# A change to a kernel

A Trainium2 kernel in raw Bass. Each change is traced through the code before it is run; then its result is given, and at the end why.

## The inputs

From the reference program:

~~~python
D_MODEL = 1024
BATCH = 1
SEQ = 1024
DEPTH = 1
DEC_BATCH = 1
DEC_SEQ = 32
PAST_LEN = 1024
CHUNK = 64
SSM_WIDTH = D_MODEL // 2
SSM_GROUP_CH = 16
SSM_GROUPS = SSM_WIDTH // SSM_GROUP_CH
SSM_STATE = 64
POOL_WIDTH = D_MODEL // 2
POOL_WINDOWS = (2, 4, 8, 16)
POOL_GROUPS = len(POOL_WINDOWS)
POOL_GROUP_CH = POOL_WIDTH // POOL_GROUPS
POOL_OUT_CH = D_MODEL // POOL_GROUPS
POOL_HIST = max(POOL_WINDOWS) - 1
IN_WIDTH = SSM_WIDTH + POOL_WIDTH + 2 * D_MODEL
D_FF = -(-8 * D_MODEL // (3 * 256)) * 256
RMS_EPS = 1e-6
A_RE_MAX = -1e-4
kernel_name = "s5_pool_gated_hybrid_stream_step"
~~~

The reference program's inputs, by name, type and shape:

~~~text
x_prompt: float32 [1, 1024, 1024]
x_sample: float32 [1, 32, 1024]
state_ssm_re: float32 [1, 1, 32, 64]
state_ssm_im: float32 [1, 1, 32, 64]
state_pool: float32 [1, 1, 15, 512]
g_mix: float32 [1, 1024]
w_in: float32 [1, 1024, 3072]
ssm_a_re: float32 [1, 32, 64]
ssm_a_im: float32 [1, 32, 64]
ssm_log_dt: float32 [1, 32]
ssm_b_re: float32 [1, 32, 64, 16]
ssm_b_im: float32 [1, 32, 64, 16]
ssm_c_re: float32 [1, 32, 16, 64]
ssm_c_im: float32 [1, 32, 16, 64]
ssm_d: float32 [1, 32, 16]
w_glu_a: float32 [1, 512, 1024]
w_glu_b: float32 [1, 512, 1024]
pool_w: float32 [1, 4, 128, 256]
pool_scale: float32 [1, 1024]
w_out: float32 [1, 1024, 1024]
g_ffn: float32 [1, 1024]
w_ffn_gate: float32 [1, 1024, 2816]
w_ffn_up: float32 [1, 1024, 2816]
w_ffn_down: float32 [1, 2816, 1024]
g_final: float32 [1024]
~~~

## The kernel

This version passes the check below. Parts that the changes do not touch are left out, as marked.

~~~python
from contextlib import ExitStack
import numpy as np
import concourse.bass as bass
from concourse import mybir
from concourse.alu_op_type import AluOpType as ALU
F32 = mybir.dt.float32
F32R = mybir.dt.float32r
I32 = mybir.dt.int32
ACT = mybir.ActivationFunctionType
ds = bass.ds
P = 128
D = 1024
SEQ, DEC = 1024, 32
T = SEQ + DEC
KD = D // P
BLK = T // 3
TT = -(-T // P)
W_SSM = W_POOL = D // 2
KS = W_SSM // P
G, H, NS = 32, 16, 64
PAIRS = G // 2
L = 8
NC = T // L
NCP = SEQ // L
NCG = NC + 1
SLOTS = NCG + 1
SEG, STEPS = 8, NCP // 8
WINDOWS = (2, 4, 8, 16)
HIST = 15
FF = 2816
FCH = FF // P // 2
EPS = 1e-6
# ... lines 33 to 38 stand in the diff
MAGIC = 12582912.0
S_GATE, T_GATE = 4, 4
S_POOL, T_POOL = 12, 12
# ... lines 42 to 45 left out
S_TAIL, T_TAIL = 102, 168
T_LAST = T_TAIL + 4
CHUNKS = ((0, 384), (384, 384), (768, 288))
def hybrid_layer(nc, t_in, t_out):
    ctx = ExitStack()
    with ctx:
        def sb(name, shape, dt=F32, stack=ctx):
            return stack.enter_context(nc.sbuf_tensor(name, shape, dt))
        def overlay(*tensors):
            with ExitStack() as stack:
                return [sb(n, s, d, stack) for n, s, d in tensors]
# ... lines 57 to 59 left out
        ones = sb("ones", [P, P])
        inv_count = sb("inv_count", [P, 4, 16])
        gains = sb("gains", [P, 4, KD])
# ... lines 63 to 65 left out
        rstd_row = sb("rstd_row", [P, T])
        ss = sb("ss", [P, 4, TT])
# ... lines 68 to 73 left out
        zeros = sb("zeros", [P, 16])
# ... lines 75 to 79 left out
        U, S, TO, CA, W, UT, pl_hi, pl_lo, gate_t = overlay(
# ... lines 81 to 89 left out
        _, WT = overlay(("pad1", [P, G * NCG], F32), ("WT", [P, 2, PAIRS, P], F32))
        q_space = G * NCG + 2 * PAIRS * SLOTS
        _, tmp_a, _, tmp_b = overlay(("pad2", [P, q_space], F32), ("tmp_a", [P, PAIRS * 9 * H], F32),
# ... lines 93 to 95 left out
        w_at = q_space + G * P + 2 * PAIRS * 9 * H
        _, x_t = overlay(("pad17", [P, w_at], F32), ("x_t", [P, XT_SLOTS, D], F32))
        diag, rstd_u = overlay(("diag", [P, TT, P], F32), ("rstd_u", [P, L, NCG], F32))
        _, gate0 = overlay(("pad24", [P, q_space + PAIRS * 9 * H], F32), ("gate0", [P, T], F32))
        _, gate1 = overlay(("pad25", [P, w_at + PAIRS * 9 * H], F32), ("gate1", [P, T], F32))
        _, gate_s = overlay(("pad26", [P, ut_at], F32), ("gate_s", [P, 2, T], F32))
        _, UP, sum_a, sum_b = overlay(("pad5", [P, ut_at], F32), ("UP", [P, T + 2 * HIST], F32),
                                      ("sum_a", [P, T + 2 * HIST], F32), ("sum_b", [P, T + 2 * HIST], F32))
        pl_at = ut_at + KS * L * NCG
        _, b_raw, prm, CT, BD = overlay(
            ("pad6", [P, pl_at], F32), ("b_raw", [P, 2, PAIRS, H], F32), ("prm", [P, 3, PAIRS], F32),
            ("CT", [P, 2, PAIRS, H], F32), ("BD", [P, 2, PAIRS, 2 * H], F32))
        _, BB, PW, pt, skip_k, K_sb = overlay(
            ("pad18", [P, pl_at + 2 * T], F32), ("BB", [P, 2, PAIRS, H], F32), ("PW", [P, 2, L + 1, PAIRS], F32),
            ("pt", [P, 30, PAIRS], F32), ("skip_k", [2 * H, PAIRS * H], F32), ("K_sb", [2 * H, PAIRS, P], F32))
        _, CA_st = overlay(("pad7", [P, w_at], F32), ("CA_st", [P, G, P], F32))
        _, S_st = overlay(("pad19", [P, w_at - 2 * PAIRS * 9 * H], F32), ("S_st", [P, G, NCG], F32))
        n_fill = 6 * (SEG - 1) * (STEPS - 1)
# ... lines 114 to 121 stand in the diff
                                   ("sig_s", [P, 2, T], F32))
        hT, _, hg_hi, hg_lo, sq, sq_sum = overlay(
            ("hT", [P, KD, T], F32), ("pad14", [P, q_space - KD * T], F32),
            ("hg_hi", [P, KD, T], F32R), ("hg_lo", [P, KD, T], F32R), ("sq", [P, 2, T], F32), ("sq_sum", [P, T], F32))
        sq_five = sq[:, :, :].rearrange("p a t -> p (a t)")[:, 0:5 * 384].rearrange("p (j c) -> p j c", j=5)
        base.close()
        f_hi, f_lo, f_g, f_s, f_u, f_h = overlay(
            ("f_hi", [P, 2, T], F32R), ("f_lo", [P, 2, T], F32R), ("f_g", [P, T], F32), ("f_s", [P, T], F32),
            ("f_u", [P, T], F32), ("f_h", [P, T], F32))
# ... lines 131 to 136 stand in the diff
        A3, B3 = bank_a[:, :, 0:BLK], bank_b[:, :, 0:BLK]
        def gate_at(n):
            return (gate0, gate1)[n][:, :] if n < 2 else gate_s[:, n % 2, :]
        def at_tile(buf, n):
            return buf[:, n, :] if isinstance(n, int) else buf[:, ds(n, 1), :].rearrange("p a t -> p (a t)")
        def last_bank(i):
            c = CHUNKS[i // KD][1]
            return (bank_a if i % 6 < 3 else bank_b)[:, i % 3, 0:c]
        def chunk(buf, i):
            c0, c = CHUNKS[i // KD]
            return buf[:, i % KD, c0:c0 + c]
        def sq_slot(i):
            b, n = i // KD, i % KD
            j = n - 3 if n > 5 else (5 * b + n - 1) % 3
            return sq_five[:, j, 0:CHUNKS[b][1]]
        def sq_adds(b):
            return KD - 1 + 5 * b
# ... lines 154 to 159 left out
        x_in = [sem(f"x_in{i}") for i in range(TT)]
        stage_in = [sem("stage_in0"), sem("stage_in1")]
        hi_ready, lo_ready = sem("hi_ready"), sem("lo_ready")
        tile_done, evac_done = sem("tile_done"), sem("evac_done")
        ones_ready, dve_step = sem("ones_ready"), sem("dve_step")
        x_squared, x_hi_ready, x_lo_ready = sem("x_squared"), sem("x_hi_ready"), sem("x_lo_ready")
        ms_ready, root_ready, diag_ready, row_ready, row_used = (
            sem("ms_ready"), sem("root_ready"), sem("diag_ready"), sem("row_ready"), sem("row_used"))
# ... lines 168 to 171 left out
        to_zero, k_ready, to_in = sem("to_zero"), sem("k_ready"), sem("to_in")
        ut_out, u_in = sem("ut_out"), sem("u_in")
# ... lines 174 to 179 left out
        y_out_dram, yt_in = sem("y_out_dram"), [sem(f"yt_in{n}") for n in range(KS)]
        y_sq, y_arg, y_sig, y_val, y_hi_ready, y_lo_ready = (
            sem("y_sq"), sem("y_arg"), sem("y_sig"), sem("y_val"), sem("y_hi_ready"), sem("y_lo_ready"))
# ... lines 183 to 185 left out
        ss_turned, hg_hi_ready, hg_lo_ready, sq_ready, sq_used = (
            sem("ss_turned"), sem("hg_hi_ready"), sem("hg_lo_ready"), sem("sq_ready"), sem("sq_used"))
        fs_ready, fh_ready, f_hi_ready, f_lo_ready = (
            sem("fs_ready"), sem("fh_ready"), sem("f_hi_ready"), sem("f_lo_ready"))
        y_scaled, y_stored = sem("y_scaled"), sem("y_stored")
# ... lines 191 to 206 left out
        def tok(tt):
            return min(P, T - tt * P)
        def slab3(slot):
            return stage[:, slot, :].rearrange("p (k n) -> p k n", n=P)
        def spill_mp(sp, g):
            for r in range(2):
                n = 2 * g + r
                sp.wait_ge(evac_done, T_POOL + 5 * g + 4 + r)
# ... lines 215 to 217 left out
        def _(sp):
            def slab(s, slot, pieces):
                if not (isinstance(s, int) and s < 2):
                    sp.wait_ge(lo_ready, s - 1)
                for i, (dst, src) in enumerate(pieces):
                    sp.dma_start(dst, src).then_inc(stage_in[slot], 16)
            def load_xs(k):
                sp.dma_start(xs[:, k, :], xT[k * P:(k + 1) * P, :]).then_inc(xs_in[k], 16)
            def load_x(tt):
                src = x_p[tt * P:(tt + 1) * P, :] if tt < SEQ // P else x_s
                if tt >= XT_SLOTS:
                    sp.wait_ge(x_squared, tt - XT_SLOTS + 1)
                sp.dma_start(x_t[0:tok(tt), tt % XT_SLOTS, :], src).then_inc(x_in[tt], 16)
            sp.dma_start(gains[:], t_in["p_gains"]).then_inc(gains_in, 16)
# ... lines 232 to 252 left out
            for tt in range(XT_SLOTS, TT):
                load_x(tt)
            def gate_slab(n):
                c0 = 2 * W_SSM + n * P
                slab(S_GATE + n, n % 2, [(slab3(n % 2), w_in[:, :, c0:c0 + P])])
            def spill_gate(n):
                sp.wait_ge(gs_sig, n + 1)
                sp.dma_start(gate_dram[n * P:(n + 1) * P, :], gate_at(n)).then_inc(gate_out[n % 2], 16)
            for n in range(4):
# ... lines 262 to 284 stand in the diff
                slab(S_POOL + 4 * g + i, i % 2, [(slab3(i % 2), w_in[:, :, c0:c0 + P])])
            def pool_w_slab(g):
                slab(S_POOL + 4 * g + 3, 1, [(stage[:, 1, 0:2 * P], pool_w[g])])
# ... lines 288 to 291 left out
            for g in range(4):
# ... lines 293 to 304 left out
                if g == 2:
# ... lines 306 to 309 left out
                    sp.wait_ge(y_out_dram, 16 * L)
                    for n in range(KS):
                        sp.dma_start(YT[:, n], y_dram[n * P:(n + 1) * P]).then_inc(yt_in[n], 16)
# ... lines 313 to 329 left out
            for n in range(KD):
                slab(S_OUT + n, n % 2, [(slab3(n % 2), w_o[:, :, n * P:(n + 1) * P])])
                if n == 1:
                    sp.wait_ge(tile_done, T_OUT)
                    for k in range(KD):
                        sp.dma_start(hT[:, k, :], xT[k * P:(k + 1) * P, :]).then_inc(xt_in[k], 16)
# ... lines 336 to 361 left out
        def _(pe):
            def tile(t, banks, slot, terms, hi, lo, ready=None, halfway=None):
                if not (isinstance(t, int) and t < 2):
                    pe.wait_ge(evac_done, t - 1)
                for i, (col, k) in enumerate(terms):
# ... lines 367 to 370 left out
                    for b in range(3):
                        for step, (w, x) in enumerate(((w_hi, hi), (w_hi, lo), (w_lo, hi))):
                            mm = pe.matmul(banks[:, b, 0:BLK], w[:, slot, col:col + P],
# ... lines 374 to 377 left out
            def rstd_rows(n, scaled, tail):
                pe.wait_ge(diag_ready, n)
                for tt in range(TT):
                    out = aux[:, tt // 4, (tt % 4) * P:(tt % 4 + 1) * P] if tt < 8 else tail
                    mm = pe.matmul(out, ones[0:tok(tt), :], scaled[0:tok(tt), tt, 0:tok(tt)], start=True, stop=True)
                mm.then_inc(row_ready, 1)
            def pair_pass(k, n, w, x, first, last):
                banks = bank_b if n else bank_a
                for b in range(3):
                    mm = pe.matmul(banks[:, b, 0:BLK], w[:, n, k * P:(k + 1) * P], x[:, k, b * BLK:(b + 1) * BLK],
# ... lines 388 to 400 left out
            for n in range(2):
                pe.wait_ge(lo_ready, n + 1)
                for k in range(KD):
                    mm = pair_pass(k, n, w_lo, x_hi, False, k == KD - 1)
# ... lines 405 to 410 left out
            def turn_k():
                pe.wait_ge(ca_ready, 1)
                pe.wait_ge(row_used, 1)
                for q in range(4):
                    if q >= 2:
                        pe.wait_ge(k_evac, q - 1)
                    for i in range(4):
                        for comp in range(2):
                            mm = pe.matmul(aux[0:2 * H, q % 2, i * P:(i + 1) * P], BD[:, comp, 4 * q + i, :],
                                           CA[:, comp, 4 * q + i, 0:P], start=(comp == 0), stop=(comp == 1))
                    mm.then_inc(k_turn, 1)
            def turn_w():
                pe.wait_ge(wt_ready, 1)
                pe.wait_ge(k_evac, 4)
                for r in range(8):
                    if r >= 2:
                        pe.wait_ge(w_evac, r - 1)
                    for i in range(4):
                        mm = pe.transpose(aux[:, r % 2, i * P:(i + 1) * P], WT[:, r // 4, 4 * (r % 4) + i, :], ident[:, :])
                    mm.then_inc(w_turn, 1)
# ... lines 431 to 444 left out
            def turn_v():
                pe.wait_ge(u_in, 16 * L)
                pe.wait_ge(w_evac, 8)
                for pr in range(PAIRS):
                    if pr >= 2:
                        pe.wait_ge(v_evac, pr - 1)
                    for comp in range(2):
                        for g2 in range(2):
                            mm = pe.matmul(aux[64 * g2:64 * g2 + 64, (pr + 1) % 2, comp * NCG:(comp + 1) * NCG],
                                           W[:, comp, pr, 64 * g2:64 * g2 + 64], U[:, 2 * pr + g2, :], start=True, stop=True)
                    mm.then_inc(v_turn, 1)
            def turn_y():
# ... lines 457 to 459 left out
                pe.wait_ge(to_in, 32 * L)
                for r in range(12):
                    g2, prs = r % 2, range(3 * (r // 2), min(3 * (r // 2) + 3, PAIRS))
                    if r >= 2:
                        pe.wait_ge(y_evac, r - 1)
                    for i, pr in enumerate(prs):
                        out = aux[:, g2, i * NCG:(i + 1) * NCG]
                        pe.matmul(out, TO[:, 2 * pr + g2, :], U[:, 2 * pr + g2, :], start=True, stop=False)
                        mm = pe.matmul(out, CA_st[:, 2 * pr + g2, :], S_st[:, 2 * pr + g2, :], start=False, stop=True)
                    mm.then_inc(y_turn, 1)
            for n in range(KD):
                pe.wait_ge(lo_ready, S_GATE + 1 + n)
# ... lines 472 to 482 stand in the diff
                if g == 1:
                    turn_y()
            pe.wait_ge(y_lo_ready, KS)
            with pe.Fori(0, 4) as m:
                for r in range(2):
                    pe.wait_ge(lo_ready, 2 * m + (S_GLU + 1 + r))
                    tile(4 * m + (T_GLU + 2 * r), bank_a, r, [(k * P, k) for k in range(KS)], y_hi, y_lo)
                    tile(4 * m + (T_GLU + 2 * r + 1), bank_b, r, [((KS + k) * P, k) for k in range(KS)], y_hi, y_lo)
            def sum_squares(n):
                pe.wait_ge(sq_used, (KD - 1) * n)
                pe.matmul(aux[:, 0, 0:TT], ones[:, :], zeros[:, 0:TT], start=True, stop=False, skip_group_check=True)
                for tt in range(TT):
                    mm = pe.matmul(aux[0:tok(tt), 0, tt:tt + 1], sq_sum[:, tt * P:tt * P + tok(tt)], ones[:, 0:1],
                                   start=False, stop=False, skip_group_check=True)
                mm.then_inc(ss_turned, 1)
# ... lines 498 to 533 left out
            def last_down(i, f):
                (c0, c), n, out = CHUNKS[i // KD], i % KD, last_bank(i)
                hi, lo = (f2_hi, f2_lo) if f else (f_hi, f_lo)
                wh, wl = (w_hi, w_lo) if f else (w2_hi, w2_lo)
                for r in range(2):
                    col = r * 4 * P + (n % 4) * P
                    for step, (w, x) in enumerate(((wh, hi), (wh, lo), (wl, hi))):
                        mm = pe.matmul(out, w[:, n // 4, col:col + P], x[:, r, c0:c0 + c],
                                       start=(f == 0 and r == 0 and step == 0), stop=(f == 1 and r == 1 and step == 2))
# ... lines 543 to 554 stand in the diff
                    pe.wait_ge(lo_ready, S_TAIL + 5 + i // 4)
                pe.wait_ge(evac_done, T_TAIL + 3 + i // 3)
                last_down(i, 0)
            pe.wait_ge(f_lo_ready, 2 * FCH)
            for i in range(3 * KD):
                if i >= 6:
                    pe.wait_ge(evac_done, T_LAST + i - 5)
                    last_down(i, 0)
                if i in (0, 4):
                    pe.wait_ge(lo_ready, S_TAIL + 7 + i // 4)
# ... lines 565 to 571 stand in the diff
                act.wait_ge(stage_in[slot], landed)
                if done is not None:
                    act.wait_ge(tile_done, done)
                act.activation(to[:, slot, 0:cols], stage[:, slot, 0:cols], ACT.Copy).then_inc(hi_ready, 1)
            def landed(s):
                return 16 * (s // 2 + 1) + (64 if s >= S_OUT else 16 * ((s - S_GLU) // 2 + 1) if s >= S_GLU else 0)
            def half(s, h):
                act.wait_ge((second_in if h else stage_in)[s], 16)
                cols = slice(h * SLAB // 2, (h + 1) * SLAB // 2)
                act.activation(w_hi[:, s, cols], stage[:, s, cols], ACT.Copy).then_inc(hi_ready if h else first_half, 1)
            def take_hi(k):
                act.wait_ge(xs_in[k], 16)
                act.activation(x_hi[:, k, :], xs[:, k, :], ACT.Copy, scale=gains[:, 0, k:k + 1]).then_inc(x_hi_ready, 1)
            def square(tt):
                act.wait_ge(x_in[tt], 16)
                row = x_t[0:tok(tt), tt % XT_SLOTS, :]
                act.activation(row, row, ACT.Square, accum_out=ss[0:tok(tt), 0, tt:tt + 1]).then_inc(x_squared, 1)
            def raw_u(n):
# ... lines 590 to 596 left out
                ins.then_inc(evac_done, 1)
# ... lines 598 to 621 left out
            def root(n):
                act.wait_ge(ms_ready, n)
                act.activation(ss[:, 1, :], ss[:, 0, :], ACT.Sqrt).then_inc(root_ready, 1)
            split(4, 0, landed(4), 3)
            raw_u(2)
            root(1)
            split(5, 1, landed(5), 4)
            act.wait_ge(row_ready, 1)
            raw_u(3)
            def gate(n):
                act.wait_ge(evac_done, T_GATE + n + 1)
                act.activation(gate_at(n), gate_at(n), ACT.Sigmoid).then_inc(gs_sig, 1)
            def split_gate(n):
                split(S_GATE + n, n % 2, landed(S_GATE + n), T_GATE + n - 1)
# ... lines 636 to 654 stand in the diff
                    act.activation(W[:, r // 4, 4 * (r % 4):4 * (r % 4) + 4, :],
                                   aux[:, r % 2, :].rearrange("p (i c) -> p i c", i=4), ACT.Copy).then_inc(w_evac, 1)
            def sigmoid_p(g, r):
                act.wait_ge(evac_done, 5 * g + T_POOL + 2 + r)
# ... lines 659 to 676 stand in the diff
                    act.wait_ge(s_ready, comp + 1)
                    for g2 in range(2):
                        act.activation(S_st[64 * comp:64 * comp + 64, g2:G:2, :], S[64 * g2:64 * g2 + 64, comp, :, 0:NCG],
                                       ACT.Copy).then_inc(s_stacked, 1)
                act.activation(out_state.rearrange("p s c q -> p c q s"), S[:, :, :, NCP:NCG + 1:NCG - NCP],
                               ACT.Copy).then_inc(st_evac, 1)
            def take_y():
                for r in range(12):
                    g2, n = r % 2, min(3, PAIRS - 3 * (r // 2))
# ... lines 686 to 700 stand in the diff
                split(n + (S_GLU + 2), r, count, None)
                act.wait_ge(merged_ready, n + 1)
                act.activation(at_tile(x_hi, n), at_tile(merged, n), ACT.Copy).then_inc(m_hi_ready, 1)
# ... lines 704 to 727 stand in the diff
            for n in (6, 7):
                glu(n, n % 2, landed(S_OUT + n - 6))
            def squares(n, i0, src):
                if n >= 3:
                    act.wait_ge(sq_used, i0 + n - 2)
                act.activation(sq[:, n % 2, :] if n else sq_sum[:, :], src, ACT.Square).then_inc(sq_ready, 1)
            for n in range(KD):
                split(S_OUT + n + 2, n % 2, landed(S_OUT + n + 2), T_OUT + n + 1)
                act.wait_ge(evac_done, T_OUT + n + 1)
                act.activation(hg_hi[:, n, :], hT[:, n, :], ACT.Copy, scale=gains[:, 1, n:n + 1]).then_inc(hg_hi_ready, 1)
                squares(n, 0, hT[:, n, :])
            def sig_f(t_gate):
                act.wait_ge(evac_done, t_gate + 1)
                act.activation(f_s[:, :], f_g[:, :], ACT.Sigmoid).then_inc(fs_ready, 1)
            def hi_f(r, count, to=f_hi):
                act.wait_ge(fh_ready, count)
                act.activation(to[:, r, :], f_h[:, :], ACT.Copy).then_inc(f_hi_ready, 1)
# ... lines 745 to 753 left out
            with act.Fori(1, FCH - 1) as c:
# ... lines 755 to 764 left out
                split(s0 + 7, 1, l0 + 48, t0 + 12)
                hi_f(1, 2 * c + 2)
            split(S_TAIL + 2, 0, landed(S_TAIL + 2), T_TAIL + 1)
            sig_f(T_TAIL)
            split(S_TAIL + 3, 1, landed(S_TAIL + 3), T_TAIL + 2)
            hi_f(0, 2 * FCH - 1, f2_hi)
            split(S_TAIL + 4, 0, landed(S_TAIL + 4), None, to=w2_hi)
            sig_f(T_TAIL + 2)
            split(S_TAIL + 5, 1, landed(S_TAIL + 5), None, to=w2_hi)
            split(S_TAIL + 6, 0, landed(S_TAIL + 6), T_TAIL + 3)
# ... lines 775 to 785 stand in the diff
                        act.wait_ge(ss_turned, 1 + b)
# ... lines 787 to 793 stand in the diff
        def _(pool):
            def lo(s, slot, cols=SLAB, hi=w_hi, to=w_lo):
                pool.wait_ge(hi_ready, s + 1)
                pool.tensor_tensor(to[:, slot, 0:cols], stage[:, slot, 0:cols], hi[:, slot, 0:cols],
# ... lines 798 to 802 left out
            pool.memset(TO[:, :, :], 0.0).then_inc(to_zero, 1)
# ... lines 804 to 808 left out
            for n in range(KD):
                lo(S_OUT + n + 2, n % 2)
                if n:
                    pool.wait_ge(sq_ready, n + 1)
                    if n >= 2:
                        pool.wait_ge(sq_used, n - 1)
                    pool.tensor_tensor(sq_sum[:, :], sq_sum[:, :], sq[:, n % 2, :], ALU.add).then_inc(sq_used, 1)
# ... lines 816 to 822 left out
            for b, (c0, c) in enumerate(CHUNKS):
                for n in range(1, 6):
                    pool.wait_ge(sq_ready, KD * (b + 1) + n + 1)
                    pool.wait_ge(sq_used, sq_adds(b) + n - 1)
                    pool.tensor_tensor(sq_sum[:, c0:c0 + c], sq_sum[:, c0:c0 + c], sq_slot(KD * b + n),
                                       ALU.add).then_inc(sq_used, 1)
        @block.vector
        def _(dve):
            steps = [0]
            def then(ins):
                steps[0] += 1
                ins.then_inc(dve_step, 1)
                dve.wait_ge(dve_step, steps[0])
            def tt_(out, a, b, op):
                return dve.tensor_tensor(out, a, b, op)
            MUL, ADD, SUB = ALU.mult, ALU.add, ALU.subtract
            dve.memset(zeros[:, :], 0.0)
            dve.memset(ss[:, :, :], 1.0)
            dve.memset(ones[:, :], 1.0).then_inc(ones_ready, 1)
            dve.wait_ge(gains_in, 16)
            for k in range(KD):
                dve.wait_ge(xs_in[k], 16)
# ... lines 845 to 852 stand in the diff
                then(tt_(ss[:, 3, c], ss[:, 2, c], ss[:, 2, c], MUL))
                then(tt_(ss[:, 3, c], ss[:, 3, c], ss[:, 0, c], MUL))
                then(dve.tensor_scalar(ss[:, 3, c], ss[:, 3, c], -0.5, 1.5, MUL, ADD))
                then(tt_(ss[:, 2, c], ss[:, 2, c], ss[:, 3, c], MUL))
                tt_(scaled[:, :, :], ident[:, :].unsqueeze(1).to_broadcast([P, w, P]),
                    ss[:, 2, c].unsqueeze(2).to_broadcast([P, w, P]), MUL).then_inc(diag_ready, 1)
            def take_rows(n, tail):
                dve.wait_ge(row_ready, n)
                dve.tensor_copy(rstd_row[:, 0:SEQ], aux[:, :, :].rearrange("p b c -> p (b c)"))
                if n == 1:
                    dve.wait_ge(evac_done, 4)
                dve.tensor_copy(rstd_row[:, SEQ:T], tail[:, 2, 384:384 + DEC]).then_inc(row_used, 1)
# ... lines 865 to 886 left out
            def scale_u(n):
                dve.wait_ge(evac_done, n + 1)
# ... lines 889 to 947 left out
            def scale_all_u():
# ... lines 949 to 955 left out
                dve.wait_ge(u_scaled, KS)
            def gate(n):
                dve.wait_ge(tile_done, T_GATE + n + 1)
                if n >= 2:
                    dve.wait_ge(gate_out[n % 2], 16 * (n // 2))
                tt_(b3(gate_at(n)), bank3(T_GATE + n), b3(rstd_row[:, :]), MUL).then_inc(evac_done, 1)
            def bank3(t):
                return B3 if t % 2 else A3
            def take_pool(g):
# ... lines 965 to 978 left out
                tt_(UP[:, 2 * HIST + SEQ:], banks[:, 2, BLK - DEC:BLK], rstd_row[:, SEQ:], MUL).then_inc(evac_done, 1)
                dve.wait_ge(evac_done, t0 + 1)
                src, dst = UP, sum_a
                for k in range(g + 1):
# ... lines 983 to 985 left out
                    src, dst = dst, (sum_b if dst is sum_a else sum_a)
# ... lines 987 to 990 left out
                tt_(dst[:, 0:16], head[:, :], UP[:, HIST:HIST + 16], SUB).then_inc(pooled_ready, 1)
                dve.wait_ge(pooled_hi, g + 1)
                tt_(pl_lo[:, :], dst[:, 0:T], pl_hi[:, :], SUB).then_inc(pooled_lo, 1)
            big = [P, PAIRS, L + 1, H]
# ... lines 995 to 998 left out
            ca = [CA[:, c].rearrange("p q (k h) -> p q k h", h=H) for c in range(2)]
            tt_(big_of(tmp_a), ct[0], pw[0], MUL)
# ... lines 1001 to 1006 stand in the diff
                                     SUB).then_inc(ca_ready, 1)
            mid = [P, PAIRS, L, H]
            def mid_of(t):
                return t[:, 0:PAIRS * L * H].rearrange("p (q k h) -> p q k h", q=PAIRS, h=H)
# ... lines 1011 to 1025 stand in the diff
            skip = skip_k[:, :].rearrange("h (q c) -> h q c", q=PAIRS)
# ... lines 1027 to 1034 stand in the diff
            then(dve.tensor_scalar(neg_a[:, 1, :], a8pow[:, 1, STEPS - 1, :], -1.0, None, MUL))
            gate(3)
            def mark(ins):
# ... lines 1038 to 1063 left out
            def scan_ends(s0, s1):
                for s in range(s0, s1):
                    advance(both[:, :, :, s, STEPS - 1], both[:, :, :, s - 1, STEPS - 1], STEPS - 1)
# ... lines 1067 to 1069 left out
            def scan_fill(c):
                for q0, w in ((0, 6), (6, 5), (11, 5)):
# ... lines 1072 to 1081 left out
                    then(tt_(sc_a[:, 0:n], sc_a[:, 0:n], sc_b[:, 0:n], SUB if c == 0 else ADD))
                    if q0 == 11:
                        tt_(dst, dst, u1, ADD).then_inc(s_ready, 1)
                        dve.wait_ge(s_ready, c + 1)
                    else:
                        then(tt_(dst, dst, u1, ADD))
            def scan_start():
                dve.wait_ge(v_evac, PAIRS)
# ... lines 1090 to 1121 stand in the diff
                if g:
                    dve.wait_ge(mp_out[r], 16 * g)
                tt_(b3(gate_t[:, r, :]), bank3(t), b3(rstd_row[:, :]), MUL).then_inc(evac_done, 1)
            def pool_last(g, r):
                t = 5 * g + T_POOL + 3 + r
                dve.wait_ge(gp_sig, 2 * g + r + 1)
                dve.wait_ge(tile_done, t + 1)
                dve.scalar_tensor_tensor(b3(gate_t[:, r, :]), bank3(t), gains[:, 3, 2 * g + r:2 * g + r + 1],
                                         b3(gate_t[:, r, :]), MUL, MUL).then_inc(evac_done, 1)
            for g in range(4):
# ... lines 1132 to 1149 stand in the diff
                    dve.wait_ge(merged_ready, n)
                dve.wait_ge(gate_in[r], m * 16 + 16)
                tt_(b3(glu_a[:, :]), A3, b3(sig_s[:, r, :]), MUL).then_inc(evac_done, 1)
                dve.wait_ge(evac_done, n * 2 + (T_GLU + 1))
                dve.wait_ge(b_sig, n + 1)
                tt_(glu_a[:, :], glu_a[:, :], glu_b[:, :], MUL).then_inc(evac_done, 1)
                dve.wait_ge(evac_done, n * 2 + (T_GLU + 2))
                dve.wait_ge(mp_in[r], m * 16 + 16)
                tt_(at_tile(merged, n), glu_a[:, :], pool_t[:, r, :], ADD).then_inc(merged_ready, 1)
                dve.wait_ge(m_hi_ready, n + 1)
                tt_(at_tile(x_lo, n), at_tile(merged, n), at_tile(x_hi, n), SUB).then_inc(m_lo_ready, 1)
# ... lines 1161 to 1165 left out
            for n in range(KD):
                dve.wait_ge(tile_done, T_OUT + n + 1)
                dve.wait_ge(xt_in[n], 16)
                tt_(b3(hT[:, n, :]), B3 if n % 2 else A3, b3(hT[:, n, :]), ADD).then_inc(evac_done, 1)
                dve.wait_ge(hg_hi_ready, n + 1)
                dve.scalar_tensor_tensor(hg_lo[:, n, :], hT[:, n, :], gains[:, 1, n:n + 1], hg_hi[:, n, :], MUL,
                                         SUB).then_inc(hg_lo_ready, 1)
# ... lines 1173 to 1175 left out
            def hidden(r, t_gate, t_up, n, step):
                dve.wait_ge(tile_done, t_gate + 1)
                tt_(b3(f_g[:, :]), A3, b3(rstd_row[:, :]), MUL).then_inc(evac_done, 1)
                dve.wait_ge(evac_done, t_gate + 1)
                dve.wait_ge(fs_ready, n + 1)
                tt_(f_g[:, :], f_g[:, :], f_s[:, :], MUL).then_inc(dve_step, 1)
                dve.wait_ge(tile_done, t_up + 1)
                tt_(b3(f_u[:, :]), B3, b3(rstd_row[:, :]), MUL).then_inc(evac_done, 1)
                dve.wait_ge(dve_step, step)
                dve.wait_ge(evac_done, t_up + 1)
                tt_(f_h[:, :], f_g[:, :], f_u[:, :], MUL).then_inc(fh_ready, 1)
            def hidden_lo(r, n, hi=f_hi, lo=f_lo):
                dve.wait_ge(f_hi_ready, n + 1)
                tt_(lo[:, r, :], f_h[:, :], hi[:, r, :], SUB).then_inc(f_lo_ready, 1)
            def add_down(t0, n):
                dve.wait_ge(tile_done, t0 + n + 1)
                tt_(b3(hT[:, n, :]), B3 if n % 2 else A3, b3(hT[:, n, :]), ADD).then_inc(evac_done, 1)
            def add_last(i):
# ... lines 1194 to 1213 stand in the diff
                hidden_lo(r, r)
            with dve.Fori(1, FCH - 1) as c:
                t0 = 12 * c + (T_LOOP - 12)
# ... lines 1217 to 1225 left out
            hidden(1, T_TAIL + 2, T_TAIL + 3, last + 1, base_step + last + 2)
            steps[0] = base_step + 2 * FCH
            hidden_lo(1, last + 1, f2_hi, f2_lo)
# ... lines 1229 to 1238 stand in the diff
                scale_last(2 * KD + n)
INPUTS = ["x_prompt", "x_sample", "state_ssm_re", "state_ssm_im", "state_pool", "g_mix", "w_in", "ssm_a_re", "ssm_a_im",
          "ssm_log_dt", "ssm_b_re", "ssm_b_im", "ssm_c_re", "ssm_c_im", "ssm_d", "w_glu_a", "w_glu_b", "pool_w",
          "pool_scale", "w_out", "g_ffn", "w_ffn_gate", "w_ffn_up", "w_ffn_down", "g_final"]
OUTPUTS = {"y": (D, T), "states": (P, 2, 2, PAIRS), "pool": (P, 2, 4, HIST)}
# ... lines 1244 to 1275 left out
~~~

## The check

Each version is built for the chip and then run in the instruction-level simulator with its race detector on. The run must end, and the outputs must be finite and agree with the reference within bounds. A version can fail by a data race, a semaphore race, a deadlock, NaN or inf, wrong values, a read of memory that it has not written, or a refusal by the build. The simulator fills memory that was never written with NaN and refuses most reads of bytes that still belong to an earlier tile.

## Change 1, to the kernel above

~~~diff
--- before.py
+++ after.py
@@ -33,6 +33,7 @@
 XT_SLOTS = 4
 SLAB = 8 * P
 GELU_C = 2.0 * 0.7978845608028654
+GELU_S = 0.044715 ** 0.5
 TWO_PI = (6.28125, 0.0019350051879882812, 3.019916050561733e-07)
 LN2 = (0.693359375, -2.12194440e-4)
 EXP_POLY = [1.0 / 5040, 1.0 / 720, 1.0 / 120, 1.0 / 24, 1.0 / 6, 0.5, 1.0]
@@ -114,8 +115,8 @@
         _, sc_a, sc_b = overlay(("pad20", [P, pl_at + 4 * T], F32), ("sc_a", [P, n_fill], F32), ("sc_b", [P, n_fill], F32))
         y_hi, y_lo = overlay(("y_hi", [P, KS, T], F32R), ("y_lo", [P, KS, T], F32R))
         _, YT = overlay(("pad9", [P, q_space], F32), ("YT", [P, KS, L, NCG], F32))
-        _, ge_a, ge_b, ge_c = overlay(("pad10", [P, w_at], F32), ("ge_a", [P, L * NCG], F32),
-                                      ("ge_b", [P, L * NCG], F32), ("ge_c", [P, T], F32))
+        _, ge_a, ge_b, ge_c = overlay(("pad10", [P, q_space + KS * L * NCG], F32), ("ge_a", [P, 2, L * NCG], F32),
+                                      ("ge_b", [P, 2, L * NCG], F32), ("ge_c", [P, 2, T], F32))
         _, merged = overlay(("pad11", [P, q_space], F32), ("merged", [P, KD, T], F32))
         _, glu_a, glu_b = overlay(("pad12", [P, w_at], F32), ("glu_a", [P, T], F32), ("glu_b", [P, T], F32))
         _, pool_t, sig_s = overlay(("pad13", [P, ut_at], F32), ("pool_t", [P, 2, T], F32),
@@ -131,6 +132,7 @@
         _, f2_hi, f2_lo = overlay(("pad15", [P, 8 * T], F32), ("f2_hi", [P, 2, T], F32R), ("f2_lo", [P, 2, T], F32R))
         _, w2_hi, w2_lo = overlay(("pad22", [P, 12 * T], F32), ("w2_hi", [P, 2, SLAB], F32R), ("w2_lo", [P, 2, SLAB], F32R))
         (diag2,) = overlay(("diag2", [P, TT, P], F32))
+        _, diag3 = overlay(("pad23", [P, 4 * T], F32), ("diag3", [P, 3, P], F32))
         bank_a = ctx.enter_context(nc.psum_tensor("bank_a", [P, 3, 512], F32))
         bank_b = ctx.enter_context(nc.psum_tensor("bank_b", [P, 3, 512], F32))
         aux = ctx.enter_context(nc.psum_tensor("aux", [P, 2, 512], F32))
@@ -262,23 +264,30 @@
                 gate_slab(n)
             sp.wait_ge(u_scaled, KS)
             sp.dma_start(u_dram.rearrange("(n p) j c -> p n j c", p=P), UT[:, :, :, :]).then_inc(ut_out, 16)
+            spill_gate(0)
+            gate_slab(4)
             sp.wait_ge(ut_out, 16)
             for i in range(L):
                 sp.dma_start(U[16 * i:16 * i + 16, :, :],
                              u_dram[:, L - 1 - i, :].rearrange("(g h) c -> h g c", h=H)).then_inc(u_in, 16)
-            spill_gate(0)
-            gate_slab(4)
             spill_gate(1)
             gate_slab(5)
             spill_gate(2)
+            sp.wait_ge(k_ready, 1)
+            sp.wait_ge(to_zero, 1)
+            for i in range(L):
+                j = L - 1 - i
+                for g2 in range(2):
+                    sp.dma_start(TO[16 * i:16 * i + 16, g2:G:2, 16 * j:P],
+                                 K_sb[16 * g2:16 * g2 + 16, :, 0:P - 16 * j]).then_inc(to_in, 16)
             gate_slab(6)
             spill_gate(3)
+            gate_slab(7)
             sp.wait_ge(v_turn, PAIRS)
             for comp in range(2):
                 for g2 in range(2):
                     sp.dma_start(CA_st[64 * comp:64 * comp + 64, g2:G:2, :],
                                  CA[64 * g2:64 * g2 + 64, comp, :, H:9 * H]).then_inc(ca_stacked, 16)
-            gate_slab(7)
             spill_gate(4)
             def pool_slab(g, i):
                 c0 = W_SSM + g * P if i == 0 else 2 * W_SSM + D + (2 * g + i - 1) * P
@@ -472,11 +481,11 @@
                 if n == 1:
                     pe.wait_ge(row_used, 1)
                 tile(T_GATE + n, bank_b if n % 2 else bank_a, n % 2, ALL, x_hi, x_lo)
-                if n == 1:
+                if n == 2:
                     turn_k()
-                if n == 2:
+                if n == 3:
                     turn_w()
-                if n == 3:
+                if n == 4:
                     turn_v()
             for g in range(4):
                 pool_group(g)
@@ -543,12 +552,26 @@
                 return mm
             def chunk_squares(b):
                 c0, c = CHUNKS[b]
-                pe.wait_ge(sq_used, sq_adds(b + 1))
-                pe.matmul(aux[:, b % 2, 0:c], ones[:, :], sq_sum[:, c0:c0 + c], start=True, stop=False)
-                for n in (6, 7):
-                    pe.wait_ge(sq_ready, KD * (b + 1) + n + 1)
-                    mm = pe.matmul(aux[:, b % 2, 0:c], ones[:, :], sq_slot(KD * b + n), start=False, stop=(n == 7))
+                pe.matmul(aux[:, 0, 3 * b:3 * b + 3], ones[:, :], zeros[:, 0:3], start=True, stop=False, skip_group_check=True)
+                for n in (5, 6, 7):
+                    if n == 5:
+                        pe.wait_ge(sq_used, sq_adds(b + 1))
+                    else:
+                        pe.wait_ge(sq_ready, KD * (b + 1) + n + 1)
+                    src = sq_sum[:, c0:c0 + c] if n == 5 else sq_slot(KD * b + n)
+                    for j in range(3):
+                        t = tok(3 * b + j)
+                        mm = pe.matmul(aux[0:t, 0, 3 * b + j:3 * b + j + 1], src[:, j * P:j * P + t], ones[:, 0:1],
+                                       start=False, stop=False, skip_group_check=True)
                 mm.then_inc(ss_turned, 1)
+            def chunk_rows(b):
+                pe.wait_ge(diag_ready, 3 + b)
+                if b:
+                    pe.wait_ge(y_scaled, KD * b)
+                for j in range(3):
+                    t = tok(3 * b + j)
+                    mm = pe.matmul(aux[:, 1, j * P:j * P + t], ones[0:t, :], diag3[0:t, j, 0:t], start=True, stop=True)
+                mm.then_inc(row_ready, 1)
             pe.wait_ge(f_lo_ready, 2 * FCH - 2)
             for i in range(6):
                 if i in (0, 4):
@@ -565,7 +588,10 @@
                 last_down(i, 1).then_inc(tile_done, 1)
                 if i >= KD and i % KD == 0:
                     chunk_squares(i // KD - 1)
+                if i > KD and i % KD == 2:
+                    chunk_rows(i // KD - 1)
             chunk_squares(2)
+            chunk_rows(2)
         @block.scalar
         def _(act):
             def split(s, slot, landed, done, cols=SLAB, to=w_hi):
@@ -636,19 +662,14 @@
             split_gate(2)
             gate(0)
             split_gate(3)
+            gate(1)
+            split_gate(4)
             for q in range(4):
                 act.wait_ge(k_turn, q + 1)
                 act.activation(K_sb[:, 4 * q:4 * q + 4, :], aux[0:2 * H, q % 2, :].rearrange("h (i c) -> h i c", i=4),
                                ACT.Copy).then_inc(k_evac, 1)
-            gate(1)
-            act.wait_ge(k_ready, 1)
-            act.wait_ge(to_zero, 1)
-            for i in range(L):
-                j = L - 1 - i
-                for g2 in range(2):
-                    act.dma_start(TO[16 * i:16 * i + 16, g2:G:2, 16 * j:P],
-                                  K_sb[16 * g2:16 * g2 + 16, :, 0:P - 16 * j]).then_inc(to_in, 16)
-            split_gate(4)
+            gate(2)
+            split_gate(5)
             def take_w():
                 for r in range(8):
                     act.wait_ge(w_turn, r + 1)
@@ -659,18 +680,17 @@
                 act.activation(gate_t[:, r, :], gate_t[:, r, :], ACT.Sigmoid).then_inc(gp_sig, 1)
             act.wait_ge(gate_out[1], 16)
             take_w()
-            gate(2)
-            split_gate(5)
             gate(3)
+            split_gate(6)
+            gate(4)
             for pr in range(PAIRS):
                 act.wait_ge(v_turn, pr + 1)
                 act.activation(S[:, :, pr, 1:NCG + 1], aux[:, (pr + 1) % 2, 0:2 * NCG].rearrange("p (a c) -> p a c", a=2),
                                ACT.Copy).then_inc(v_evac, 1)
-            for n in range(4, KD):
-                if n < KD - 2:
-                    split_gate(n + 2)
-                else:
-                    split(S_POOL + n - (KD - 2), n % 2, landed(S_POOL + n - (KD - 2)), T_POOL + n - (KD - 1))
+            split_gate(7)
+            gate(5)
+            for n in (6, 7):
+                split(S_POOL + n - (KD - 2), n % 2, landed(S_POOL + n - (KD - 2)), T_POOL + n - (KD - 1))
                 gate(n)
             def stack_states():
                 for comp in range(2):
@@ -686,15 +706,19 @@
                     act.wait_ge(y_turn, r + 1)
                     act.activation(U[:, 6 * (r // 2) + g2:6 * (r // 2) + 2 * n:2, :],
                                    aux[:, g2, 0:n * NCG].rearrange("p (i c) -> p i c", i=n), ACT.Copy).then_inc(y_evac, 1)
-            def gelu(n):
-                act.wait_ge(yt_in[n], 16)
-                if n:
-                    act.wait_ge(y_val, n)
-                act.activation(ge_a[:, :], YT[:, n].rearrange("p j c -> p (j c)"), ACT.Square).then_inc(y_sq, 1)
-                act.wait_ge(y_arg, n + 1)
-                act.activation(ge_b[:, :], ge_a[:, :], ACT.Sigmoid, scale=GELU_C).then_inc(y_sig, 1)
-                act.wait_ge(y_val, n + 1)
-                act.activation(y_hi[:, n, :], ge_c[:, :], ACT.Copy).then_inc(y_hi_ready, 1)
+            def gelu(pair):
+                for n in pair:
+                    act.wait_ge(yt_in[n], 16)
+                    if n >= 2:
+                        act.wait_ge(y_val, n - 1)
+                    act.activation(ge_a[:, n % 2, :], YT[:, n].rearrange("p j c -> p (j c)"), ACT.Square,
+                                   scale=GELU_S).then_inc(y_sq, 1)
+                for n in pair:
+                    act.wait_ge(y_arg, n + 1)
+                    act.activation(ge_b[:, n % 2, :], ge_a[:, n % 2, :], ACT.Sigmoid, scale=GELU_C).then_inc(y_sig, 1)
+                for n in pair:
+                    act.wait_ge(y_val, n + 1)
+                    act.activation(y_hi[:, n, :], ge_c[:, n % 2, :], ACT.Copy).then_inc(y_hi_ready, 1)
             def glu(n, r, count):
                 act.wait_ge(tile_done, n * 2 + (T_GLU + 2))
                 act.activation(b3(glu_b[:, :]), B3, ACT.Sigmoid).then_inc(b_sig, 1)
@@ -704,24 +728,23 @@
             for g in range(4):
                 s0, t0 = 4 * g + S_POOL, 5 * g + T_POOL
                 split(s0 + 2, 0, landed(s0 + 2), t0 + 1)
+                if g == 1:
+                    stack_states()
                 act.wait_ge(pooled_ready, g + 1)
                 act.activation(pl_hi[:, :], (sum_b if g % 2 == 0 else sum_a)[:, 0:T], ACT.Copy).then_inc(pooled_hi, 1)
                 act.dma_start(t_out["pool"][:, 0, g, :], UP[:, SEQ:SEQ + HIST]).then_inc(pool_out, 16)
                 act.dma_start(t_out["pool"][:, 1, g, :], UP[:, T + HIST:T + 2 * HIST]).then_inc(pool_out, 16)
-                if g == 3:
-                    gelu(2)
                 split(s0 + 3, 1, landed(s0 + 3), t0 + 2, cols=2 * P)
                 sigmoid_p(g, 0)
-                if g >= 2:
-                    gelu(0 if g == 2 else 3)
+                if g == 2:
+                    gelu((0, 1))
                 split(s0 + 4, 0, landed(s0 + 4), t0 + 3)
                 sigmoid_p(g, 1)
                 split(s0 + 5, 1, landed(s0 + 5), t0 + 5)
                 if g == 1:
-                    stack_states()
                     take_y()
                 if g == 2:
-                    gelu(1)
+                    gelu((2, 3))
             with act.Fori(0, 3) as m:
                 for r in range(2):
                     glu(2 * m + r, r, 32 * m + (landed(S_GLU) + 32))
@@ -775,11 +798,12 @@
             hi_f(1, 2 * FCH, f2_hi)
             split(S_TAIL + 7, 1, landed(S_TAIL + 7), T_TAIL + 4)
             def chunk_root(b):
-                c = CHUNKS[b][1]
                 act.wait_ge(ms_ready, 3 + b)
-                act.activation(f_s[:, 0:c], f_g[:, 0:c], ACT.Sqrt).then_inc(root_ready, 1)
+                cols = slice(3 * b, 3 * b + 3)
+                act.activation(ss[:, 1, cols], ss[:, 0, cols], ACT.Sqrt).then_inc(root_ready, 1)
             for i in range(3 * KD):
-                n, b, (c0, c) = i % KD, i // KD, CHUNKS[i // KD]
+                n, (c0, c) = i % KD, CHUNKS[i // KD]
+                b = i // KD
                 act.wait_ge(evac_done, T_LAST + i + 1)
                 if n > 5:
                     if b:
@@ -787,7 +811,7 @@
                 elif n and 5 * b + n > 3:
                     act.wait_ge(sq_used, KD - 1 + 5 * b + n - 3)
                 act.activation(sq_slot(i) if n else sq_sum[:, c0:c0 + c], chunk(hT, i), ACT.Square).then_inc(sq_ready, 1)
-                if b and n == 1:
+                if b and n == 0:
                     chunk_root(b - 1)
             chunk_root(2)
         @block.gpsimd
@@ -845,8 +869,8 @@
                 dve.wait_ge(x_hi_ready, k + 1)
                 dve.scalar_tensor_tensor(x_lo[:, k, :], xs[:, k, :], gains[:, 0, k:k + 1], x_hi[:, k, :], MUL,
                                          SUB).then_inc(x_lo_ready, 1)
-            def inverse_root(n, mean_in, scaled):
-                c, w = slice(0, TT), TT
+            def inverse_root(n, mean_in, scaled, c=slice(0, TT)):
+                w = c.stop - c.start
                 dve.tensor_scalar(ss[:, 0, c], mean_in, 1.0 / D, EPS, MUL, ADD).then_inc(ms_ready, 1)
                 dve.wait_ge(root_ready, n)
                 then(dve.reciprocal(ss[:, 2, c], ss[:, 1, c]))
@@ -1001,6 +1025,7 @@
             then(tt_(big_of(tmp_b), ct[1], pw[1], MUL))
             then(tt_(ca[0], big_of(tmp_a), big_of(tmp_b), SUB))
             scale_all_u()
+            gate(0)
             tt_(big_of(tmp_a), ct[0], pw[1], MUL)
             then(tt_(big_of(tmp_b), ct[1], pw[0], MUL))
             dve.scalar_tensor_tensor(CA[:, 1].rearrange("p q c -> p (q c)"), tmp_a[:, :], -1.0, tmp_b[:, :], MUL,
@@ -1011,15 +1036,16 @@
             pw = [PW[:, c, 0:L, :].rearrange("p k q -> p q k").unsqueeze(3).to_broadcast(mid) for c in range(2)]
             bb = [BB[:, c].unsqueeze(2).to_broadcast(mid) for c in range(2)]
             wt = [WT[:, c].rearrange("p q (k h) -> p q k h", h=H) for c in range(2)]
-            gate(0)
+            gate(1)
             dve.wait_ge(ca_ready, 1)
             tt_(mid_of(tmp_a), bb[0], pw[0], MUL)
             then(tt_(mid_of(tmp_b), bb[1], pw[1], MUL))
             then(tt_(wt[0], mid_of(tmp_a), mid_of(tmp_b), SUB))
-            gate(1)
             tt_(mid_of(tmp_a), bb[0], pw[1], MUL)
             then(tt_(mid_of(tmp_b), bb[1], pw[0], MUL))
             tt_(wt[1], mid_of(tmp_a), mid_of(tmp_b), ADD).then_inc(wt_ready, 1)
+            dve.wait_ge(ut_out, 16)
+            gate(2)
             dve.wait_ge(k_evac, 4)
             dve.wait_ge(inv_in, 64)
             lag0 = K_sb[:, :, 0:H]
@@ -1027,8 +1053,6 @@
             then(tt_(skip, eye2[:, :].unsqueeze(1).to_broadcast([2 * H, PAIRS, H]),
                      d_skip[:, :].unsqueeze(2).to_broadcast([2 * H, PAIRS, H]), MUL))
             tt_(lag0, lag0, skip, ADD).then_inc(k_ready, 1)
-            dve.wait_ge(ut_out, 16)
-            gate(2)
             then(dve.tensor_copy(a8pow[:, :, 0, :], PW[:, :, L, :]))
             powers(a8pow, STEPS, tp1, tp2)
             then(dve.tensor_scalar(neg_a[:, 0, :], a8pow[:, 1, 0, :], -1.0, None, MUL))
@@ -1090,32 +1114,34 @@
                 dve.wait_ge(to_in, 32 * L)
                 then(dve.memset(S[:, :, :, 0:1], 0.0))
                 then(dve.tensor_copy(S[:, :, :, NCP + 1], state0[:, :, :]))
+            gate(4)
             scan_start()
             scan_steps(1, 5)
-            gate(4)
+            gate(5)
             scan_steps(5, 9)
-            gate(5)
+            gate(6)
             scan_steps(9, 13)
-            gate(6)
+            gate(7)
             scan_steps(13, STEPS)
-            scan_ends(1, 3)
-            gate(7)
-            scan_ends(3, SEG)
+            scan_ends(1, SEG)
             scan_sample()
-            def gelu(n):
-                y = YT[:, n].rearrange("p j c -> p (j c)")
-                dve.wait_ge(y_sq, n + 1)
-                then(dve.tensor_scalar(ge_a[:, :], ge_a[:, :], 0.044715, 1.0, MUL, ADD))
-                tt_(ge_a[:, :], ge_a[:, :], y, MUL).then_inc(y_arg, 1)
-                dve.wait_ge(y_sig, n + 1)
-                if n:
-                    dve.wait_ge(y_hi_ready, n)
-                s = ge_b[:, :].rearrange("p (j c) -> p j c", c=NCG)
-                tt_(ge_c[:, 0:SEQ].rearrange("p (c j) -> p j c", j=L), YT[:, n, :, 0:NCP], s[:, :, 0:NCP], MUL)
-                tt_(ge_c[:, SEQ:T].rearrange("p (c j) -> p j c", j=L), YT[:, n, :, NCP + 1:], s[:, :, NCP + 1:],
-                    MUL).then_inc(y_val, 1)
-                dve.wait_ge(y_hi_ready, n + 1)
-                tt_(y_lo[:, n, :], ge_c[:, :], y_hi[:, n, :], SUB).then_inc(y_lo_ready, 1)
+            def gelu(pair):
+                for n in pair:
+                    y = YT[:, n].rearrange("p j c -> p (j c)")
+                    dve.wait_ge(y_sq, n + 1)
+                    dve.scalar_tensor_tensor(ge_a[:, n % 2, :], ge_a[:, n % 2, :], 1.0, y, ADD, MUL).then_inc(y_arg, 1)
+                for n in pair:
+                    dve.wait_ge(y_sig, n + 1)
+                    if n >= 2:
+                        dve.wait_ge(y_hi_ready, n - 1)
+                    s = ge_b[:, n % 2, :].rearrange("p (j c) -> p j c", c=NCG)
+                    c = ge_c[:, n % 2, :]
+                    tt_(c[:, 0:SEQ].rearrange("p (c j) -> p j c", j=L), YT[:, n, :, 0:NCP], s[:, :, 0:NCP], MUL)
+                    tt_(c[:, SEQ:T].rearrange("p (c j) -> p j c", j=L), YT[:, n, :, NCP + 1:], s[:, :, NCP + 1:],
+                        MUL).then_inc(y_val, 1)
+                for n in pair:
+                    dve.wait_ge(y_hi_ready, n + 1)
+                    tt_(y_lo[:, n, :], ge_c[:, n % 2, :], y_hi[:, n, :], SUB).then_inc(y_lo_ready, 1)
             def pool_gate(g, r):
                 t = 5 * g + T_POOL + 1 + r
                 dve.wait_ge(tile_done, t + 1)
@@ -1132,18 +1158,16 @@
                 take_pool(g)
                 if g == 0:
                     scan_fill(0)
-                if g == 3:
-                    gelu(2)
                 pool_gate(g, 0)
-                if g >= 2:
-                    gelu(0 if g == 2 else 3)
+                if g == 2:
+                    gelu((0, 1))
                 pool_gate(g, 1)
                 for r in range(2):
                     pool_last(g, r)
                 if g == 0:
                     scan_fill(1)
                 if g == 2:
-                    gelu(1)
+                    gelu((2, 3))
             def merge(n, m, r):
                 dve.wait_ge(tile_done, n * 2 + (T_GLU + 1))
                 if not (isinstance(n, int) and n == 0):
@@ -1194,20 +1218,15 @@
                 dve.wait_ge(tile_done, T_LAST + i + 1)
                 tt_(chunk(hT, i), last_bank(i), chunk(hT, i), ADD).then_inc(evac_done, 1)
             def chunk_rstd(b):
-                c0, c = CHUNKS[b]
-                mean, root, tmp, row = f_g[:, 0:c], f_s[:, 0:c], f_u[:, 0:c], rstd_row[:, c0:c0 + c]
                 dve.wait_ge(ss_turned, 2 + b)
-                dve.tensor_scalar(mean, aux[:, b % 2, 0:c], 1.0 / D, EPS, MUL, ADD).then_inc(ms_ready, 1)
-                dve.wait_ge(root_ready, 3 + b)
-                then(dve.reciprocal(row, root))
-                then(dve.scalar_tensor_tensor(tmp, row, -0.5, row, MUL, MUL))
-                then(tt_(tmp, tmp, mean, MUL))
-                then(dve.scalar_tensor_tensor(row, tmp, 1.5, row, ADD, MUL))
+                inverse_root(3 + b, aux[:, 0, 3 * b:3 * b + 3], diag3, slice(3 * b, 3 * b + 3))
             def scale_last(i):
-                c0, c = CHUNKS[i // KD]
+                c = CHUNKS[i // KD][1]
+                dve.wait_ge(row_ready, 3 + i // KD)
+                dve.wait_ge(evac_done, T_LAST + i + 1)
                 dve.wait_ge(sq_ready, KD + i + 1)
-                dve.scalar_tensor_tensor(chunk(hT, i), chunk(hT, i), gains[:, 2, i % KD:i % KD + 1], rstd_row[:, c0:c0 + c],
-                                         MUL, MUL).then_inc(y_scaled, 1)
+                dve.scalar_tensor_tensor(chunk(hT, i), chunk(hT, i), gains[:, 2, i % KD:i % KD + 1], aux[:, 1, 0:c], MUL,
+                                         MUL).then_inc(y_scaled, 1)
             base_step = steps[0]
             for r in range(2):
                 hidden(r, T_FFN + 2 * r, T_FFN + 2 * r + 1, r, base_step + r + 1)
@@ -1229,10 +1248,10 @@
             for i in range(3 * KD):
                 n, b = i % KD, i // KD
                 add_last(i)
-                if b and n == 1:
+                if b and n == 0:
                     chunk_rstd(b - 1)
-                if b and 3 <= n:
-                    for m in ((0, 1), (2, 3), (4, 5), (6,), (7,))[n - 3]:
+                if b and n >= 3:
+                    for m in ((0, 1), (2, 3), (4, 5), (6, 7), ())[n - 3]:
                         scale_last(KD * (b - 1) + m)
             chunk_rstd(2)
             for n in range(KD):
~~~

### Trace

1. Hunks in order.
- `GELU_S`: constant sqrt(0.044715).
- `ge_a/ge_b/ge_c` double, base moved from `w_at` to `q_space + KS*L*NCG`.
- `diag3` [P,3,P] at 4T of the tail overlay.
- SP: `spill_gate(0)`/`gate_slab(4)` go before the U loads; TO copies move here from ACT; `gate_slab(7)` precedes the CA_st copies.
- PE: `turn_k/w/v` one gate tile later; `chunk_squares` makes columns in aux bank 0; `chunk_rows` fills aux bank 1.
- ACT: gates, splits and evacuations reordered; `stack_states` earlier; `gelu` by pairs; `chunk_root` on `ss`.
- DVE: `inverse_root` takes a column slice; gates moved; `gelu` by pairs; `chunk_rstd`/`scale_last` rewritten.

2. Do the larger ge buffers land on live data? L*NCG = 8*133 = 1064, so YT covers q..q+4256 (q = q_space = 8544). ge_a is q+4256..6384, ge_b ..8512, ge_c ..10624. S_st sits at q+4096..8352 and CA_st at q+8704..12800. Both are read by `turn_y`. The first ge write waits `yt_in[n]`, which SP issues after `y_out_dram, 16 * L`; that traffic carries U rewritten by `take_y`, after the y matmuls. Later owners: `merged` (q..q+8448) is written by DVE after its `gelu`, which has waited `y_sig` and `y_hi_ready`. `glu_b` (q+9760..) overlaps ge_c[1], but ACT writes it after a GLU tile, and PE held those for `y_lo_ready, KS`. Placement holds.

3. Slot reuse inside paired gelu, n = 0..3. ACT n=2 rewrites ge_a[0] after `y_val, 1`; its own sigmoid read came earlier. That `y_val` also covers DVE's read of ge_b[0] before the next sigmoid write. n=3 waits 2. DVE n=2 rewrites ge_c[0] after `y_hi_ready, 1`; its own y_lo read of slot 0 is covered by `gp_sig`, which `pool_last(2,1)` waits before pair (2,3): ACT raises it after waiting `evac_done` of `pool_gate(2,1)`, a DVE instruction behind that read. Arithmetic: Square with scale s gives 0.044715y²; `(ge_a + 1.0) * y` matches the old argument. ACT and DVE both place (0,1) after the first gate of g=2 and (2,3) at the end of g=2. `pool_last(2,·)` needs splits s0+3 and s0+4, which ACT issues before pair (2,3). No cycle.

4. Gate-phase deadlock? DVE order: gate(0), ca_ready, gate(1), wt_ready, gate(2), k_evac wait, k_ready, gate(3), gate(4), scan_start. PE: tiles 0,1,2, turn_k, tile 3, turn_w, tile 4, turn_v. Tile 2 (t=6) waits evac 5, from gate(0). Tile 3 waits 6, gate(1). ACT runs gate(0), split 3, gate(1), split 4 (tile_done 7 = tile 2), K evacuation, gate(2), split 5, take_w, gate(3), split 6, gate(4), V evacuation. gate(2) on DVE needs `ut_out` and `gate_out[0]` 16; SP sends both first. Slab 5 follows spill 1 (gs_sig 2), already satisfied by ACT.

5. SP now waits `k_ready` and `to_zero` before slab 6. k_ready needs only gate(2) and K evacuation. Pool's lines before the memset are left out; but the old ACT waited `to_zero` before split_gate(4), so the memset cannot sit behind lo of slab 8, hence not behind slab 6. Slab 7 waits lo_ready 10, from split 5. `v_turn` comes from turn_v after tile 4, whose slab landed long before. gate(4) on DVE needs tile 4 and spill 2; then scan_start waits v_evac, which ACT reaches after gate(4). gate(5) needs spill 3 (gs_sig 4) and tile 5. No cycle.

6. Does early gate(0) hit anything? gate0 is q+2304..3360; tmp_a is q..q+2304 exactly, CA begins q+4096. gate1 is w_at+2304, after tmp_b. gate(2) writes gate_s over UT, under `dve.wait_ge(ut_out, 16)`, which moved with it. W over gate1 keeps `act.wait_ge(gate_out[1], 16)`.

7. TO copies on SP: count 8*2*16 = 256 = 32*L. `scan_start` and `turn_y` wait it in full, so K_sb stays until read; completion is by semaphore, not by queue.

8. `stack_states` earlier: S_st overlays CA, which the CA_st copies read under `ca_stacked`. `s_ready` 1 and 2 come from scan_fill at g=0, so no stall cycle. The printed lines do not show who waits `ca_stacked` before it; parts of scan_fill, take_pool and SP are left out. The move skips g=1's `pooled_ready`, sigmoids and later splits. This stays an unproved edge, not a finding.

9. Tail sums. The zero matmul starts bank 0 columns 3b..3b+2, then nine matmuls add with start=False. As the Trainium skill's PSUM page states, a start clears written bits of the whole bank, so earlier chunks must have been read. chunk_squares(1) is at i=16; chunk_rows(0) at i=10 waited `diag_ready, 3`, which follows DVE's read of chunk 0. The same wait also separates PE writes from DVE reads in bank 0. chunk_squares(2) follows chunk_rows(1). Token sizes 128,128,32 for b=2; partitions 32..127 of column 8 are zero, giving finite rstd.

10. Tail rows. diag_ready is 1, 2 before, so 3+b; row_ready likewise. b=0: PE i=8 squares need sq_ready 16 (ACT i=7). DVE adds i=8, then chunk_rstd(0); ACT squares i=8, then chunk_root(0). PE i=10 emits rows; DVE i=11 scales. chunk_rows(1) waits y_scaled 8, reached at DVE i=14, so bank 1 is not overwritten while read. diag3 is rewritten only after scale_last passed row_ready. It lies in f_g, last read by DVE itself and by a sigmoid covered by fs_ready. After the loop, y_scaled 16 is reached at i=22.

11. Operands: `scale_last` has one PSUM tensor input plus an SBUF scalar, legal for VectorE. ss slices [P,3] match w=3. ACT's sq slots 3,4 wait `ss_turned, 1 + b`, unchanged.

12. Forecast: a pass is expected. The riskiest new access is reuse of aux bank 1 by `chunk_rows`, closed by `pe.wait_ge(y_scaled, KD * b)`. The remaining doubt is the unprinted order between the CA copies and the earlier `stack_states`, which would be a data race.

Verdict before the run: it passes the check (chance of passing: 77 in 100).

### Result

The version passed the check. It also gave the right result on a Trainium2 chip.

## Why change 1 passed

A near version deadlocked:

~~~text
DeadlockException: Deadlock detected!
simulate(): machine quiescent with 64 timeline(s) still parked — deadlock:
  core 0 I-1208: parked on SemWait { wait: SyncWait { sync_type: semaphore, id: 169, ant_name: Some("v_evac"), wait_mode: sem_ge_imm, wait_value: Some(1), wait_reg: None }, receive_overhead_ns: 29 }
  core 0 I-145: parked on SemWait { wait: SyncWait { sync_type: semaphore, id: 168, ant_name: Some("v_turn"), wait_mode: sem_ge_imm, wait_value: Some(16), wait_reg: None }, receive_overhead_ns: 0 }
[cut]
~~~

From that version to this one:

~~~diff
--- before.py
+++ after.py
@@ -684,9 +684,9 @@
             split_gate(6)
             gate(4)
-            split_gate(7)
             for pr in range(PAIRS):
                 act.wait_ge(v_turn, pr + 1)
                 act.activation(S[:, :, pr, 1:NCG + 1], aux[:, (pr + 1) % 2, 0:2 * NCG].rearrange("p (a c) -> p a c", a=2),
                                ACT.Copy).then_inc(v_evac, 1)
+            split_gate(7)
             gate(5)
             for n in (6, 7):
~~~

The tightest place is ACT's order around `turn_v`. PE now issues gate tile 4, then `turn_v`, and gate tile 5 only afterwards. In `turn_v`, pair 2 waits `v_evac` 1, which only ACT's evacuation loop raises.

Before that loop ACT's last split is `split_gate(6)`. Its `done` is T_GATE + 6 - 1 = 9, met by gate tile 4, which PE issues before `turn_v`. `split_gate(7)` asks for 4 + 7 - 1 = 10, met only by gate tile 5. Standing after the evacuation loop, it closes no cycle.

The near version had `split_gate(7)` before the loop. ACT then waited for tile 5, tile 5 stood behind `turn_v`, and `turn_v` waited for ACT. The message fits: I-1208 is parked on `v_evac` value 1, exactly pair 2's wait (likely PE). I-145 is parked on `v_turn` value 16, SP's `sp.wait_ge(v_turn, PAIRS)` before the CA_st copies. SP is a victim, since `gate_slab(7)` was already ahead of it. ACT's own parked line is not among those printed.

The rule comes from the code: a wait on one engine's queue may not need work that stands behind a wait for something later in that same queue.

The trace in hindsight. The forecast was right. Step 4 lists the decisive order and step 5 says of `v_evac`, "which ACT reaches after gate(4)", though neither computes split 6's 9 against split 7's 10.

Step 5 is false in "k_ready needs only gate(2) and K evacuation": `dve.wait_ge(inv_in, 64)` also precedes it. Step 9 is false in "so earlier chunks must have been read": the skill's PSUM page says a start clears bits, not data, so finished sums survive; the read must still be ordered against bank collisions.

Steps 5, 6 and 8 rest partly on left-out lines (Pool's memset waits, the base overlay list, `ca_stacked`). The pass shows that the simulator found no race in step 8's doubt; the chip's right result does not prove that edge.

To carry over. When transposes or matmul passes are moved between tiles on PE, compute the `tile_done` value of every ACT split placed before the matching evacuation loop, and check that its tile is issued ahead of the pass that waits for that loop.
